# A change to a kernel

A Trainium2 kernel in raw Bass. Each change is traced through the code before it is run; then its result is given, and at the end why.

## The inputs

From the reference program:

~~~python
D_MODEL = 1024
BATCH = 1
SEQ = 512
DEPTH = 1
DEC_BATCH = 1
DEC_SEQ = 512
PAST_LEN = 128
GRID_W = 64
EPS = 1e-6
SSD_HEAD_DIM = 64
D_INNER = D_MODEL // 2
SSD_HEADS = D_INNER // SSD_HEAD_DIM
SSD_GROUPS = 2
SSD_STATE = 64
SSD_CHUNK = 128
CONV_W = 4
CONV_LEFT = (CONV_W - 1) // 2
CONV_CH = D_INNER + 2 * SSD_GROUPS * SSD_STATE
DT_MIN = 0.001
DT_MAX = 0.1
NA_HEADS = 4
NA_HEAD_DIM = D_MODEL // 16
NA_WIDTH = NA_HEADS * NA_HEAD_DIM
NA_MAX_KH = 8
NA_KW = 16
POOL_WINDOWS = (2, 4, 8, 16)
POOL_GROUPS = 4
POOL_WIDTH = D_MODEL - D_INNER - NA_WIDTH
POOL_GROUP_DIM = POOL_WIDTH // POOL_GROUPS
D_MIX = D_INNER + NA_WIDTH + POOL_WIDTH
D_IN = D_INNER + CONV_CH + 2 * SSD_HEADS + 3 * NA_WIDTH + POOL_WIDTH
SPLIT_POINTS = (D_INNER, D_INNER + CONV_CH, D_INNER + CONV_CH + 2 * SSD_HEADS, D_INNER + CONV_CH + 2 * SSD_HEADS + NA_WIDTH, D_INNER + CONV_CH + 2 * SSD_HEADS + 2 * NA_WIDTH, D_INNER + CONV_CH + 2 * SSD_HEADS + 3 * NA_WIDTH)
N_MEM = 256
~~~

The reference program's inputs, by name, type and shape:

~~~text
x_prompt: float32 [1, 512, 1024]
x_sample: float32 [1, 512, 1024]
mem_prompt: float32 [1, 256, 1024]
mem_sample: float32 [1, 256, 1024]
norm_mix: float32 [1, 1024]
w_in: float32 [1, 1024, 2320]
conv_w: float32 [1, 4, 768]
conv_b: float32 [1, 768]
dt_bias: float32 [1, 2, 8]
a_log: float32 [1, 2, 8]
d_skip: float32 [1, 8]
ssd_norm: float32 [1, 512]
na_q_norm: float32 [1, 64]
na_k_norm: float32 [1, 64]
na_rpb: float32 [1, 4, 15, 31]
pool_w: float32 [1, 4, 64, 64]
pool_scale: float32 [1, 256]
w_out: float32 [1, 1024, 1024]
norm_xa: float32 [1, 1024]
norm_mem: float32 [1, 1024]
w_xq: float32 [1, 1024, 512]
w_xkv: float32 [1, 1024, 1024]
xq_norm: float32 [1, 128]
xk_norm: float32 [1, 128]
w_xo: float32 [1, 512, 1024]
norm_ffn: float32 [1, 1024]
w_router_group: float32 [1, 1024, 4]
b_router_group: float32 [1, 4]
w_router_expert: float32 [1, 1024, 32]
b_router_expert: float32 [1, 32]
w_e_gate: float32 [1, 32, 1024, 256]
w_e_up: float32 [1, 32, 1024, 256]
w_e_down: float32 [1, 32, 256, 1024]
~~~

## The kernel

This version passes the check below. Parts that the changes do not touch are left out, as marked.

~~~python
from contextlib import ExitStack
import concourse.bass as bass
import numpy as np
from concourse import mybir
F32 = mybir.dt.float32
F32R = mybir.dt.float32r
F16 = mybir.dt.float16
BF16 = mybir.dt.bfloat16
I32 = mybir.dt.int32
U32 = mybir.dt.uint32
ALU = mybir.AluOpType
ACT = mybir.ActivationFunctionType
AX_X = mybir.AxisListType.X
P = 128
D = 1024
KT = D // P
SEQS = 2
T = 512
TPS = T // P
NT = SEQS * TPS
# ... lines 21 to 32 left out
NG, EPG, NE = 4, 8, 32
DE = 256
NO = (2 * NT * P - 1) // P
# ... lines 36 to 38 left out
N_RAW = 2
# ... lines 40 to 46 left out
def timeline():
# ... lines 48 to 51 left out
    def spread(main, *others):
        n, out = len(main), []
        for i, step in enumerate(main):
# ... lines 55 to 130 left out
    return tl + [("place",)]
# ... lines 132 to 140 left out
def bank_uses(step):
    kind = step[0]
    if kind == "conv" or kind in ("vc", "vt", "dtp", "z", "mv", "hn1", "dt", "sback", "sout", "router", "dtt", "out", "rank", "place"):
# ... lines 144 to 172 left out
class Plan:
    def __init__(self):
        self.tl = timeline()
        self.place = {}
        self.nth = {}
        seen = {}
        for step in self.tl:
# ... lines 180 to 182 left out
            for j in range(bank_uses(step)):
                n = len(self.place)
                self.place[step, j] = n
        self.use_at = {n: k for k, n in self.place.items()}
        self.free_no, count = {}, [0] * N_BANKS
        for n in range(len(self.place)):
# ... lines 189 to 201 left out
        self.raw_no = {r: i for i, r in enumerate(self.raws)}
        self.ht = [x for x in self.tl if (x[0] == "hT" and x[1] != "ffn") or x[0] == "mixT"]
        self.ht_no = {x: i for i, x in enumerate(self.ht)}
        self.hs = [x for x in self.tl if x[0] == "hT" or x[0] == "mixT"]
        self.hs_no = {x: i for i, x in enumerate(self.hs)}
# ... lines 207 to 235 left out
def encoder_layer(nc, dram, out):
# ... lines 237 to 239 left out
    with ctx:
        def sem(name):
            return ctx.enter_context(nc.semaphore(name))
# ... lines 243 to 248 left out
        r_ps = ctx.enter_context(nc.psum_tensor("r_ps", [P, 512], F32))
# ... lines 250 to 253 left out
        px_dram = nc.dram_tensor("partial_rows", (NT * P, D), F32).ap()
# ... lines 255 to 276 left out
        qT = carve(2, T)
        kT = carve(2, T)
        v_sb = carve(TPS, NA_H * NA_D)
        cacc = carve(2, T)
        assert taken[0] == TPS * D
        xs = carve(TPS, D_INNER)
        bT = carve(T)
        cT = carve(T)
# ... lines 285 to 289 left out
        hTh = sb("hTh", [P, KT, T], F32R)
        hTl = sb("hTl", [P, KT, T], F32R)
# ... lines 292 to 296 left out
        sqb = sb("sqb", [P, 512])
# ... lines 298 to 301 left out
        prob = sb("prob", [P, 4, 256])
# ... lines 303 to 322 left out
        def sm(name, shape, dt=F32):
            return mix_stack.enter_context(nc.sbuf_tensor(name, shape, dt))
        nao = sm("nao", [P, 2, T])
        bias_in = sm("bias_in", [P, 2, 2, ROWS, 32])
        bias_ed = sm("bias_ed", [P, 2, 2, ROWS, 16])
        cth = sm("cth", [P, T])
        up = sm("up", [P, T + 16])
        wa = sm("wa", [P, T + 16])
        wb = sm("wb", [P, T + 16])
# ... lines 332 to 378 left out
        gi8 = sb("gi8", [P, NT, 8], U32)
        em8 = sb("em8", [P, NT, 8])
        ei8 = sb("ei8", [P, NT, 8], U32)
        r_pen = sb("r_pen", [P, NG])
        r_ix = sb("r_ix", [P, 1])
        eix = sb("eix", [P, NT, 2])
        r_e = sb("r_e", [P, NE])
        r_both1 = sb("r_both1", [P, 2, NE])
        rk = sb("rk", [P, 2, NT])
        assert nc.sbuf_base <= LIMIT
        stk.close()
        oneh_p = nc.alloc_sbuf_tensor_at("oneh_p", [P, 2 * NT, P], BF16, offset=at["raw0"])
# ... lines 391 to 393 left out
        def se(name, shape, base, off=0, dt=F32):
            return nc.alloc_sbuf_tensor_at(name, shape, dt, offset=at[base] + off)
        K4 = 4096
        g_place = ("Wh0", "Wl0", "hTh", "hTl")
        egr = [se(f"egr{i}", [P, 2, KT, DE], b) for i, b in enumerate(g_place)]
        egl = [se(f"egl{i}", [P, 2, KT, DE], b, 0, F32R) for i, b in enumerate(g_place)]
        edr = [se(f"edr{i}", [P, 2, D], "xkT", 2 * K4 * i) for i in range(3)]
        edl = [se(f"edl{i}", [P, 2, D], "xkT", 2 * K4 * i, F32R) for i in range(3)]
        ghi = [se(f"ghi{i}", [P, 2, KT, DE], "x_sb", 4 * K4 * i, F32R) for i in range(2)]
        dhi = [se("dhi0", [P, 2, D], "Wl1", 0, F32R), se("dhi1", [P, 2, D], "raw0", 0, F32R)]
        xgH = [se(f"xgH{i}", [P, KT, P], "Wh1", 2 * K4 * i, F32R) for i in range(2)]
        xgL = [se(f"xgL{i}", [P, KT, P], "Wh1", 2 * K4 * i + K4, F32R) for i in range(2)]
        xg = [se("xg0", [P, D], "Wl1", 2 * K4), se("xg1", [P, D], "Wl1", 3 * K4), se("xg2", [P, D], "probT")]
        pg = [se(f"pg{i}", [P, D], b) for i, b in enumerate(("xn", "gain", "sqb", "prob"))]
        small = [at["xkT"] + 6 * K4]
        def sw(name, shape, dt=F32):
            t = nc.alloc_sbuf_tensor_at(name, shape, dt, offset=small[0])
            small[0] += -(-int(np.prod(shape[1:])) * (2 if dt == BF16 else 4) // 32) * 32
            assert small[0] <= at["router_b"]
            return t
        eth = sw("eth", [P, DE])
        ehb = sw("ehb", [P, DE])
# ... lines 416 to 422 stand in the diff
        hrow = sw("hrow", [P, NE])
        hrow1 = sw("hrow1", [P, NE])
# ... lines 425 to 451 stand in the diff
        cnt_done = sem("cnt_done")
        csum_done = sem("csum_done")
        slots_done = sem("slots_done")
        ids_done = sem("ids_done")
        g_in = sem("g_in")
        g_exp = sem("g_exp")
# ... lines 458 to 463 stand in the diff
        ed_ld = [sem(f"ed_ld{i}") for i in range(3)]
        ghi_done = sem("ghi_done")
        dhi_done = sem("dhi_done")
        glo_done = sem("glo_done")
        dlo_done = sem("dlo_done")
        g_used = sem("g_used")
        d_used = sem("d_used")
        xg_ld = [sem(f"xg_ld{i}") for i in range(3)]
        pg_ld = [sem(f"pg_ld{i}") for i in range(4)]
        xg_full = sem("xg_full")
        xg_high = sem("xg_high")
        xg_low = sem("xg_low")
        th_done = sem("th_done")
        hb_done = sem("hb_done")
        hb_full = sem("hb_full")
# ... lines 479 to 485 stand in the diff
        f_row = sem("f_row")
        anchored = sem("anchored")
        f_ld = [sem(f"f_ld{j}") for j in range(3)]
        f_v = sem("f_v")
        f_a = sem("f_a")
        f_pe = sem("f_pe")
        def expert(n):
            return n % NG * EPG + n // NG
        def further(eng, body, first=None):
            eng.wait_ge(count_done, 1)
            count = eng.value_load(ovi[0:1, NO:NO + 1], min_val=0, max_val=NO)
            with eng.If(count > 0):
                if first is not None:
                    first()
                with eng.Fori(0, NO) as b:
# ... lines 501 to 558 left out
        def pb(step, j=0):
            return bank[plan.place[step, j] % N_BANKS]
        def wait_full(eng, step, j=0):
            n = plan.place[step, j]
            eng.wait_ge(full[n % N_BANKS], n // N_BANKS + 1)
        def wait_released(eng, step, j=0):
# ... lines 565 to 567 left out
            else:
                n = plan.place[step, j]
                eng.wait_ge(free[n % N_BANKS], plan.free_no[step, j])
        def take(pe, step, j=0):
            n = plan.place[step, j]
# ... lines 573 to 575 left out
        def is_full(step, j=0):
            return full[plan.place[step, j] % N_BANKS]
        def is_free(step, j=0):
            return free[plan.place[step, j] % N_BANKS]
# ... lines 580 to 647 left out
        def _(sp):
            def released_raw(r):
                step = plan.raws[r]
                if step[0] == "w":
                    sp.wait_ge(w_low, 1 + nth(*step))
                elif step[0] == "norm":
                    sp.wait_ge(xn_done, 1 + nth(*step))
                else:
                    sp.wait_ge(low, 2 * plan.ht_no[step] + 2)
            for step in plan.loads:
                if step[0] == "xld":
                    i = step[1]
                    if i == 0:
                        wait_released(sp, ("nav", 1, 3))
                        wait_released(sp, ("convT", 1, 3))
                    elif i == TPS:
                        sp.wait_ge(ssd_st[SEQS - 1], 16 * TPS)
                    sp.dma_start(x_sb[:, i, :], dram["x"][i // TPS][0][(i % TPS) * P:(i % TPS + 1) * P, :])\
# ... lines 666 to 671 left out
                done = raw_full[r % N_RAW]
                if step[0] == "w":
                    u, q = step[1], step[2]
                    if u < 10 and u % 5 == U_BCU:
# ... lines 676 to 678 left out
                        sp.dma_start(v[:, :, 0:256], w[:, :, c:c + 256]).then_inc(done, 16)
                        sp.dma_start(v[:, :, 256:512], w[:, :, OFF_U:OFF_U + 256]).then_inc(done, 16)
                    elif u < 10 and u % 5 == U_V:
                        w = dram["w_in"][0][2 * q * P:(2 * q + 2) * P, :].rearrange("(k p) n -> p k n", p=P)
                        v = slot[:, :].rearrange("p (k n) -> p k n", k=2)
                        sp.dma_start(v[:, :, 0:256], w[:, :, OFF_V:OFF_V + 256]).then_inc(done, 16)
                        sp.dma_start(v[:, :, 256:272], w[:, :, OFF_DT:OFF_DT + 16]).then_inc(done, 16)
                    elif u == U_XO:
                        for a in range(2):
                            sp.dma_start(slot[:, a * 512:(a + 1) * 512],
                                         dram["w_xo"][0][q * P:(q + 1) * P, a * 512:(a + 1) * 512]).then_inc(done, 16)
                    else:
                        name, c0, n = col_range(u)
                        for a in range(2):
                            k = 2 * q + a
                            sp.dma_start(slot[:, a * 512:(a + 1) * 512],
                                         dram[name][0][k * P:(k + 1) * P, c0:c0 + n]).then_inc(done, 16)
                else:
                    i = step[2]
                    if step[0] == "mixT":
                        if i % TPS == 0:
                            sp.wait_ge(ssd_st[i // TPS], 16 * TPS)
                            sp.wait_ge(nao_st[i // TPS], 16 * 2)
                            sp.wait_ge(po_st[i // TPS], 16 * 2)
# ... lines 703 to 707 left out
                    for a in range(2):
                        sp.dma_start(slot[:, a * 512:(a + 1) * 512], src[:, a * 512:(a + 1) * 512]).then_inc(done, 16)
            def load_piece(e, to, j, done):
                w = dram[("w_e_gate", "w_e_up", "w_e_down")[j]][0]
                w = w[e] if isinstance(e, int) else w[bass.ds(e, 1)].rearrange("o d n -> (o d) n")
                to = to[:, j, :, :] if j < 2 else to[:, :, :]
                sp.dma_start(to, w.rearrange("(p k) n -> p k n", p=P)).then_inc(done, 16)
            def load_in(n):
                if n > 3:
                    sp.wait_ge(g_used, n - 3)
                for j in range(2):
                    load_piece(expert(n), egr[n % 4], j, eg_ld[n % 4][j])
            def load_down(n):
                if n == 0:
                    wait_full(sp, ("xs1", NT - 1), 1)
                    wait_released(sp, ("xs1", NT - 1), 1)
                elif n == 1:
                    wait_full(sp, ("xav", NT - 1))
                elif n == 2:
                    wait_full(sp, ("router", NT - 1))
                else:
                    sp.wait_ge(d_used, n - 2)
                load_piece(expert(n), edr[n % 3], 2, ed_ld[n % 3])
            wait_full(sp, ("hn1", "xq", NT - 1))
            for n in range(4):
                load_in(n)
            for n in range(3):
                load_down(n)
            for n in range(4, NE):
# ... lines 737 to 742 stand in the diff
            def more(b):
                e = sp.value_load(ovi[0:1, bass.ds(b, 1)], min_val=0, max_val=NE - 1)
                sp.wait_ge(d_used, b + NE)
                for j in range(3):
                    load_piece(e, egr[0] if j < 2 else edr[0], j, f_ld[j])
            further(sp, more, more_first)
        @block.tensor
        def _(pe):
            def three(dst, ah, al, bh, bl, first, last):
                pe.matmul(dst, ah, bh, start=first, stop=False)
# ... lines 753 to 780 left out
            for step in TL:
# ... lines 782 to 839 left out
                elif kind == "uT":
                    m = step[2]
                    pe.wait_ge(u_win, 1 + nth(*step))
                    for j in range(2):
                        b = take(pe, step, j)
                        r = slice(64 * j, 64 * j + 64)
                        pe.matmul(b[r, :], pw_sb[r, m, :], up[r, 8:T + 8], start=True, stop=True)\
                            .then_inc(is_full(step, j), 1)
                elif kind == "dt":
                    pe.wait_ge(dt_v, 4 * nth(*step) + 2)
                    b = take(pe, step)
                    for dr in range(2):
                        for j, a in enumerate((laH, laL)):
                            pe.matmul(b[:, dr * 32:dr * 32 + 32].rearrange("p (c h) -> p c h", c=TPS),
                                      tri_r[:, dr, :], a[:, :, dr * 8:dr * 8 + 8], start=j == 0, stop=j == 1)
                    for j, a in enumerate((laH, laL)):
# ... lines 856 to 864 left out
                elif kind == "sdec":
# ... lines 866 to 873 left out
                    for dr in range(2):
                        for hh in range(2):
                            b = take(pe, step, 2 + 2 * dr + hh)
                            for h in range(4):
                                e = dr * 8 + hh * 4 + h
                                for j, a in enumerate((laH, laL)):
# ... lines 880 to 937 left out
                elif kind == "na2":
# ... lines 939 to 942 left out
                    for half in range(n_bk):
                        b = take(pe, step, half)
                        for j in range(4):
                            if m < 3:
                                h, blk = divmod(4 * half + j, 2)
                                src = prob[:, h, blk * P:(blk + 1) * P]
                            else:
                                src = prob[:, j, 0:P]
# ... lines 951 to 998 left out
                elif kind == "xs2":
                    i = step[1]
                    pe.wait_ge(prob_done, 1 + sm_no(2, i))
                    for half in range(2):
                        b = take(pe, step, half)
                        for j in range(4):
                            h, kt = divmod(4 * half + j, 2)
                            last = pe.transpose(b[:, j * P:(j + 1) * P], prob[:, h, kt * P:(kt + 1) * P], ident[:, :])
# ... lines 1007 to 1051 left out
                elif kind == "place":
                    pe.wait_ge(slots_done, NT)
                    b = take(pe, step)
                    for j in range(2 * NT):
                        last = pe.matmul(b[:, 0:2 * NE].rearrange("p (a b) -> p a b", a=2), oneh_p[:, j, :],
                                         idv[:, j // NT, j % NT, :, :], start=j == 0, stop=j == 2 * NT - 1)
                    last.then_inc(is_full(step), 1)
            for n in range(len(plan.place) - N_BANKS, len(plan.place)):
# ... lines 1060 to 1085 left out
            def down(n):
                pe.wait_ge(hb_low, n + 1)
                pe.wait_ge(dlo_done, n + 1)
                if n:
                    pe.wait_ge(ey_done, n)
                lo = edl[n % 3]
                for half in range(2):
                    c = slice(half * 512, half * 512 + 512)
                    for k in range(2):
                        last = three(y_ps[:, c], hbH[:, k, :], hbL[:, k, :], dhi[n % 2][:, k, c], lo[:, k, c], k == 0,
                                     k == 1)
                last.then_inc(d_used, 1)
            turn_rows(0)
            gate_up(0)
# ... lines 1100 to 1106 stand in the diff
                turn_hidden(n - 1)
                if n + 1 < NE:
                    turn_rows(n + 1)
                gate_up(n)
                down(n - 1)
            turn_hidden(NE - 1)
            down(NE - 1)
            def more_first():
# ... lines 1115 to 1121 stand in the diff
                pe.wait_ge(ey_done, NE)
            def more(b):
                pe.wait_ge(f_row, 32 * b + 32)
                for k in range(KT):
                    last = pe.transpose(xg_ps[:, k * P:(k + 1) * P], xg[0][:, k:D:KT], ident[:, :])
                last.then_inc(f_pe, 1)
                pe.wait_ge(f_v, 5 * b + 2)
                for k in range(KT):
                    last = three(gu_ps[0][:, :].rearrange("p (a n) -> p a n", a=2), xgH[0][:, k, :], xgL[0][:, k, :],
                                 ghi[0][:, :, k, :], egl[0][:, :, k, :], k == 0, k == KT - 1)
                last.then_inc(f_pe, 1)
# ... lines 1133 to 1146 left out
        def _(act):
            chain = [0]
            def link(ins):
                chain[0] += 1
                ins.then_inc(a_chain, 1)
                act.wait_ge(a_chain, chain[0])
# ... lines 1153 to 1156 left out
            def row(ap, count, offset=0):
                return bass.AP(ap.tensor, offset, [[0, P], [1, count]])
# ... lines 1159 to 1182 left out
            for step in TL:
# ... lines 1184 to 1202 left out
                elif kind == "norm":
# ... lines 1204 to 1220 left out
                    if st == "ffn":
                        act.dma_start(px_dram[i * P:(i + 1) * P, :], x_sb[:, i, :]).then_inc(x_st[i], 16)
# ... lines 1223 to 1245 left out
                elif kind == "hn1":
# ... lines 1247 to 1252 left out
                    act.activation(sqb[:, :], pb(step)[:, :], ACT.Square).then_inc(hsq, 1)
# ... lines 1254 to 1299 left out
                elif kind == "u":
# ... lines 1301 to 1306 left out
                    copy(up[:, 8:T + 8], pb(step)[:, :]).then_inc(is_free(step), 1)
                elif kind == "z":
# ... lines 1309 to 1313 left out
                    act.activation(sqb[:, :], pb(step)[:, :], ACT.Tanh, scale=0.5).then_inc(zt_done, 1)
# ... lines 1315 to 1341 left out
                elif kind in ("na1", "xs1"):
# ... lines 1343 to 1347 left out
                    for j in range(4):
                        src = pb(step, j // 2)[:, (j % 2) * 256:(j % 2) * 256 + 256] if kind == "xs1" else prob[:, j, 0:w]
                        ins = act.activation(prob[:, j, 0:w], src, ACT.Exp, bias=nmx[:, j:j + 1],
# ... lines 1351 to 1428 left out
        def _(dve):
            chain = [0]
            def link(ins):
                chain[0] += 1
                ins.then_inc(s_chain, 1)
                dve.wait_ge(s_chain, chain[0])
            tt, ts, stt = dve.tensor_tensor, dve.tensor_scalar, dve.scalar_tensor_tensor
            dve.wait_ge(first_ld, 16 * N_FIRST)
            def derive_constants():
                dve.wait_ge(const_ld, 16 * N_CONST)
                dve.tensor_copy(tri_r[:, :, :], tri_in).then_inc(init, 1)
                ts(ones_r[:, :], ident[:, :], 0.0, 1.0, ALU.mult, ALU.add).then_inc(init, 1)
                ts(g_na[:, 0:1], g_na[:, 0:1], NA_D ** -0.5, None, ALU.mult).then_inc(init, 1)
                ts(g_xa[:, 0:1], g_xa[:, 0:1], XA_D ** -0.5, None, ALU.mult).then_inc(init, 1)
                ts(cwh[:, :, :], cw[:, :, :], 0.5, None, ALU.mult).then_inc(init, 1)
                ts(cbh[:, :], cb[:, :], 0.5, None, ALU.mult).then_inc(init, 1)
# ... lines 1445 to 1448 left out
                ts(a_row[:, :], a_row[:, :], -1.0, None, ALU.mult).then_inc(init, 1)
# ... lines 1450 to 1455 left out
            def normalise(step):
# ... lines 1457 to 1462 left out
                tt(prob[:, :, 0:w], prob[:, :, 0:w], per_head(prs[:, :], w), ALU.mult).then_inc(prob_done, 1)
# ... lines 1464 to 1467 left out
            for step in TL:
# ... lines 1469 to 1483 left out
                elif kind == "norm":
# ... lines 1485 to 1491 left out
                    stt(to[:, :], src, rs[:, k:k + 1], g[:, :], ALU.mult, ALU.mult).then_inc(xn_done, 1)
# ... lines 1493 to 1501 left out
                elif kind == "hn1":
# ... lines 1503 to 1507 left out
                    dve.tensor_reduce(hss[:, 0:g], heads(sqb[:, :], g), AX_X, ALU.add).then_inc(hsum, 1)
# ... lines 1509 to 1519 left out
                elif kind == "hn3":
# ... lines 1521 to 1524 left out
                    if st == "qk":
                        for pair in range(2):
                            q = b[:, pair * P:(pair + 1) * P].rearrange("p (r c) -> p r c", r=2)
                            r0 = 2 * (i % TPS)
                            ts(qT[:, pair, 0:384].rearrange("p (m r c) -> p r m c", m=3, r=ROWS)[:, r0:r0 + 2, :, :],
                               q[:, :, 8:56].rearrange("p r (m c) -> p r m c", m=3), g_na[:, 0:1], None, ALU.mult)
                            for side in range(2):
                                at = 384 + 64 * side + 8 * r0
                                ts(qT[:, pair, at:at + 16].rearrange("p (r c) -> p r c", r=2),
                                   q[:, :, 56 * side:56 * side + 8], g_na[:, 0:1], None, ALU.mult)
                        ts(kT[:, :, c], b[:, 256:512].rearrange("p (a t) -> p a t", a=2), g_na[:, 1:2], None,
                           ALU.mult).then_inc(is_free(step), 1)
                    elif st == "mk":
                        wait_na_pool(dve)
                        ts(xkT[:, :, c], b[:, :].rearrange("p (a t) -> p a t", a=4), g_xa[:, 1:2], None, ALU.mult)\
                            .then_inc(is_free(step), 1)
                    else:
                        ts(xqT[:, :, :], b[:, :].rearrange("p (a t) -> p a t", a=4), g_xa[:, 0:1], None, ALU.mult)\
                            .then_inc(is_free(step), 1)
                elif kind == "conv":
# ... lines 1545 to 1551 left out
                    link(ts(acc, b[:, :], cwh[:, m, 1:2], cbh[:, m:m + 1], ALU.mult, ALU.add))
                    for j, sh in ((0, -1), (2, 1), (3, 2)):
                        to = slice(max(0, -sh), T - max(0, sh))
                        frm = slice(max(0, sh), T - max(0, -sh))
                        ins = stt(acc[:, to], b[:, frm], cwh[:, m, j:j + 1], acc[:, to], ALU.mult, ALU.add)
# ... lines 1557 to 1561 left out
                    stt(dst, cth[:, :], 1.0, cacc[:, k % 2, :], ALU.add, ALU.mult).then_inc(conv_out, 1)
                elif kind == "z":
# ... lines 1564 to 1567 left out
                    stt(zg[:, :], sqb[:, :], 1.0, pb(step)[:, :], ALU.add, ALU.mult).then_inc(zg_done, 1)
                elif kind == "uT":
                    s, m = step[1], step[2]
                    for j in range(2):
                        r = slice(64 * j, 64 * j + 64)
                        wait_full(dve, step, j)
                        ts(wa[r, 0:T], pb(step, j)[r, :], p_scale[r, m:m + 1], None, ALU.mult)\
                            .then_inc(is_free(step, j), 1)
                elif kind == "dtv":
# ... lines 1577 to 1581 left out
                    stt(dt2[:, :, :], dt1[:, :, :], -1.0, dt1[:, :, :], ALU.mult, ALU.max).then_inc(dt_v, 1)
                    dve.wait_ge(dt_a, 2 * k + 1)
                    link(stt(dts[:, :, :], dt1[:, :, :], 0.0, dts[:, :, :], ALU.max, ALU.add))
# ... lines 1585 to 1587 left out
                elif kind == "dt":
# ... lines 1589 to 1595 left out
                    ts(ncs[:, :, :, :], cs[:, :, :, :], -1.0, None, ALU.mult)
# ... lines 1597 to 1603 left out
                elif kind in ("sback", "sy"):
# ... lines 1605 to 1643 left out
                    if kind == "sy":
# ... lines 1645 to 1650 left out
                        for g in range(SSD_G):
                            r = slice(256 * g, 256 * g + 256)
                            ins = ts(y2[:, r], y1[:, r], yrs[:, g:g + 1], None, ALU.mult)
# ... lines 1654 to 1681 left out
                elif kind == "sout":
# ... lines 1683 to 1685 left out
                    for j in range(4):
                        ins = ts(y1[:, j * P:(j + 1) * P], pb(step)[:, j * P:(j + 1) * P], ssd_g[:, j:j + 1], None, ALU.mult)
                    ins.then_inc(is_free(step), 1)
                elif kind == "na1":
# ... lines 1690 to 1693 left out
                    for par in range(2):
                        wait_full(dve, step, par)
                        for pair in range(2):
                            dst = prob[:, 2 * par + pair, 0:w]
# ... lines 1698 to 1707 left out
                    link(dve.tensor_reduce(mx[:, :], prob[:, :, 0:w], AX_X, ALU.max))
                    ts(nmx[:, :], mx[:, :], -1.0, None, ALU.mult).then_inc(max_done, 1)
                    normalise(step)
                elif kind == "xs1":
# ... lines 1712 to 1716 left out
                    ts(nmx[:, :], mx[:, :], -1.0, None, ALU.mult).then_inc(max_done, 1)
# ... lines 1718 to 1756 left out
                elif kind == "router":
# ... lines 1758 to 1761 left out
                    if i == 0:
                        ts(tri_b[:, :], iota_p[:, :], token0[:, 0:1], None, ALU.is_gt)
                        ts(ones_b[:, :], iota_p[:, :], 0.0, 1.0, ALU.mult, ALU.add)
# ... lines 1765 to 1767 left out
                elif kind == "topk":
# ... lines 1769 to 1773 left out
                    link(ts(r_pen[:, :], iota_e[:, 0:NG], r_ix[:, 0:1], NEG, ALU.not_equal, ALU.mult))
# ... lines 1775 to 1778 left out
                    link(dve.tensor_copy(eix[:, i, :], ei8[:, i, 0:2]))
                    for c in range(2):
                        ins = ts(oh[:, c, i, :], iota_e[:, :], eix[:, i, c:c + 1], None, ALU.is_equal)
# ... lines 1782 to 1786 left out
                    ts(idv[:, :, i, 0, :], oh[:, :, i, :], token1[:, 0:1], None, ALU.mult)
                    ts(idv[:, :, i, 1, :], oh[:, :, i, :], float(i), None, ALU.mult)
                elif kind == "slots":
# ... lines 1790 to 1795 left out
                    link(dve.tensor_reduce(rk[:, :, i], r_both1[:, :, :], AX_X, ALU.add))
                    for c in range(2):
                        ins = ts(oneh_p[:, c * NT + i, :], iota_p[:, :], rk[:, c, i:i + 1], None, ALU.is_equal)
                    ins.then_inc(slots_done, 1)
                elif kind == "place":
# ... lines 1801 to 1803 left out
                    ts(hrow2[:, :], r_id[:, 0, :], 0.0, 5000.0, ALU.is_equal, ALU.mult)
                    link(stt(hrow[:, :], r_id[:, 1, :], float(P), r_id[:, 0, :], ALU.mult, ALU.add))
                    stt(idh[:, :], hrow[:, :], -1.0, hrow2[:, :], ALU.add, ALU.add).then_inc(ids_done, 1)
                    stt(hrow1[:, :], hrow[:, :], -1.0, hrow2[:, :], ALU.add, ALU.add).then_inc(is_free(step), 1)
# ... lines 1808 to 1811 left out
            wait_released(dve, ("place",))
# ... lines 1813 to 1823 left out
                    .then_inc(dlo_done, 1)
            def hidden(n):
                dve.wait_ge(th_done, n + 1)
                if n:
                    dve.wait_ge(hb_full, n)
                b = gu_ps[n % 2]
                tt(ehb[:, :], eth[:, :], b[:, DE:2 * DE], ALU.mult).then_inc(hb_done, 1)
            def hidden_low(n):
                dve.wait_ge(hb_high, n + 1)
                tt(hbL[:, :, :], hb_ps[:, 0:2 * P].rearrange("p (a b) -> p a b", a=2), hbH[:, :, :].bitcast(F32),
# ... lines 1834 to 1839 stand in the diff
                    .then_inc(ey_done, 1)
            def gate_values():
                dve.wait_ge(g_exp, 1)
                link(dve.tensor_reduce(r_t[:, 2, :], r_g[:, :, :], AX_X, ALU.add))
                link(ts(r_t[:, 3, :], r_t[:, 1, :], 1.0, None, ALU.add))
                link(tt(r_t[:, 2, :], r_t[:, 2, :], r_t[:, 3, :], ALU.mult))
                link(dve.reciprocal(r_t[:, 3, :], r_t[:, 2, :]))
                link(tt(gates[:, 1, :], r_t[:, 3, :], r_t[:, 1, :], ALU.mult))
                link(dve.tensor_copy(gates[:, 0, :], r_t[:, 3, :]))
                link(dve.tensor_copy(gsp[:, 0, :, :], gates[:, :, :]))
# ... lines 1850 to 1876 stand in the diff
                link(ts(dst, dst, ROUND, 0.0, ALU.subtract, ALU.max))
            def counts():
                dve.memset(ov[:, 2, :], 1.0)
                link(ts(n_e[:, :], r_ps[:, 4 * NE:5 * NE], 1.0, None, ALU.subtract))
                whole_blocks(ov[:, 0, :], n_e[:, :])
                link(dve.tensor_tensor_scan(ov[:, 1, :], ov[:, 2, :], ov[:, 0, :], 0.0, ALU.mult, ALU.add))
                link(tt(ov[:, 3, :], ov[:, 1, :], ov[:, 0, :], ALU.subtract))
                dve.tensor_copy(ovi[:, NO:NO + 1], ov[:, 1, NE - 1:NE]).then_inc(count_done, 1)
            gate_low(0, 1)
            down_low(0)
# ... lines 1887 to 1893 left out
            down_low(1)
            for n in range(1, NE):
                hidden_low(n - 1)
                if n + 1 < NE:
                    rows_low(n + 1)
                    gate_low(n + 1, 0)
                    gate_low(n + 1, 1)
                hidden(n)
                add_rows(n - 1)
                if n + 1 < NE:
# ... lines 1904 to 1914 stand in the diff
                link(tt(ov3[:, 0, :, :], ov3[:, 0, :, :], along(iota_e[:, 0:NE], NO), ALU.mult))
                link(dve.tensor_reduce(ovx[:, :], ov3[:, 0, :, :], AX_X, ALU.add))
                link(dve.tensor_copy(ovi[:, 0:NO], ovx[:, :]))
                link(tt(r_both[:, :, :, :], oh[:, :, :, :],
                        ov[:, 3, :].unsqueeze(1).unsqueeze(1).to_broadcast([P, 2, NT, NE]), ALU.mult))
                link(dve.tensor_reduce(pos[:, 0, :, :], r_both[:, :, :, :], AX_X, ALU.add))
                whole_blocks(pos[:, 1, :, :], rk[:, :, :])
                link(stt(pos[:, 2, :, :], pos[:, 1, :, :], -float(P), rk[:, :, :], ALU.mult, ALU.add))
                link(ts(pos[:, 3, :, :], pos[:, 1, :, :], 0.5, 1000.0, ALU.is_lt, ALU.mult))
                link(tt(pos[:, 0, :, :], pos[:, 0, :, :], pos[:, 3, :, :], ALU.add))
                link(stt(pos[:, 0, :, :], pos[:, 1, :, :], -1.0, pos[:, 0, :, :], ALU.add, ALU.add))
                flat = lambda v: v.rearrange("p c t -> p (c t)")
                link(tt(oneh_p[:, :, :], along(iota_p[:, :], 2 * NT), over(flat(pos[:, 2, :, :]), P), ALU.is_equal))
                oh_o = r_both[:, :, :, 0:NO + 1].rearrange("p c t e -> p (c t) e")
                link(tt(oh_o, along(iota_e[:, 0:NO + 1], 2 * NT), over(flat(pos[:, 0, :, :]), NO + 1), ALU.is_equal))
                for c in range(2):
# ... lines 1931 to 1959 stand in the diff
                dve.wait_ge(f_a, 4 * b + 2)
                tt(xgL[0][:, :, :].rearrange("p a b -> p (a b)"), xg_ps[:, :],
                   xgH[0][:, :, :].rearrange("p a b -> p (a b)").bitcast(F32), ALU.subtract).then_inc(f_v, 1)
                dve.wait_ge(f_a, 4 * b + 3)
                tt(ehb[:, :], eth[:, :], gu_ps[0][:, DE:2 * DE], ALU.mult).then_inc(f_v, 1)
                dve.wait_ge(f_a, 4 * b + 4)
                tt(hbL[:, :, :], hb_ps[:, 0:2 * P].rearrange("p (a b) -> p a b", a=2), hbH[:, :, :].bitcast(F32),
                   ALU.subtract).then_inc(f_v, 1)
                dve.wait_ge(d_used, b + NE + 1)
                stt(pg[0][:, :], y_ps[:, :], fgate[:, 0:1], pg[0][:, :], ALU.mult, ALU.add).then_inc(f_v, 1)
            further(dve, more, more_first)
        @block.gpsimd
        def _(pool):
            chain = [0]
            def link(ins):
                chain[0] += 1
                ins.then_inc(p_chain, 1)
                pool.wait_ge(p_chain, chain[0])
# ... lines 1978 to 1990 left out
            for step in TL:
# ... lines 1992 to 1998 left out
                elif kind == "gain":
# ... lines 2000 to 2003 left out
                    pool.dma_start(NORMED[step[1]][1][:, :], bass.AP(dram[name].tensor, 0, [[0, P], [1, D]])).then_inc(gain_ld[step[1]], 16)
                    if step[1] == "ffn":
# ... lines 2006 to 2016 left out
                        for w, b_, o, m in parts:
                            pool.dma_start(router_w[:, :, o:o + m], dram[w][0].rearrange("(k p) n -> p k n", p=P))\
                                .then_inc(router_ld, 16)
                            pool.dma_start(router_b[:, o:o + m], bass.AP(dram[b_].tensor, 0, [[0, P], [1, m]]))\
# ... lines 2021 to 2036 left out
                elif kind == "u":
# ... lines 2038 to 2041 left out
                    n = T + 16
# ... lines 2043 to 2051 left out
                    for j, w in enumerate((wa, wb)):
                        r = slice(64 * j, 64 * j + 64)
                        pool.tensor_scalar(w[r, 16:T], w[r, 16:T], p_inv[r, m, 0:1], None, ALU.mult)
                        pool.tensor_tensor(w[r, 8:16], w[r, 8:16], p_inv[r, m, 1:9], ALU.mult)
                        link(pool.tensor_tensor(w[r, T:T + 8], w[r, T:T + 8], p_inv[r, m, 9:17], ALU.mult))
                    for j, w in enumerate((wa, wb)):
                        r = slice(64 * j, 64 * j + 64)
                        ins = pool.tensor_tensor(up[r, 8:T + 8], w[r, 8:T + 8], up[r, 8:T + 8], ALU.subtract)
                    ins.then_inc(u_win, 1)
                elif kind == "uT":
# ... lines 2062 to 2064 left out
                    pool.dma_start(mix_dram[s * TPS:(s + 1) * TPS, :, 6 + m, :].rearrange("c p t -> p c t"),
                                   wa[:, 0:T].rearrange("p (c t) -> p c t", c=TPS)).then_inc(po_st[s], 16)
# ... lines 2067 to 2105 left out
            last_row, last_half = pool.to_reg(NT * P - 1), pool.to_reg(T - 1)
            def fetch(to, table, idx, bound):
                return pool.indirect_dma_start(out=to, out_offset=None, in_=table,
                                               in_offset=bass.IndirectOffsetOnAxis(ap=idx, axis=0),
                                               bounds_check=bound, oob_is_err=False)
            def spread_rows(table, idx, frm, bound):
                return pool.indirect_dma_start(out=table, out_offset=bass.IndirectOffsetOnAxis(ap=idx, axis=0), in_=frm,
                                               in_offset=None, bounds_check=bound, oob_is_err=False)
            def gather_rows(n):
                e = expert(n)
                if n > 2:
                    pool.wait_ge(xg_full, 2 * n - 4)
                fetch(xg[n % 3][:, :], hn_dram, idh[:, e:e + 1], last_row).then_inc(xg_ld[n % 3], 16)
# ... lines 2119 to 2133 stand in the diff
            for i in range(NT):
                pool.wait_ge(x_st[i], 16)
            gather_rows(2)
# ... lines 2137 to 2155 stand in the diff
                pool.wait_ge(f_id, b + 1)
                pool.wait_ge(anchored, 3 * b + 1)
                pool.tensor_tensor(anchor[:, :], token0[:, 0:1], token1[:, 0:1], ALU.add).then_inc(anchored, 1)
                fetch(xg[0][:, :], hn_dram, fid[0][:, 0:1], last_row).then_inc(f_row, 16)
                fetch(pg[0][:, :], px_dram, fid[0][:, 0:1], last_row).then_inc(f_row, 16)
# ... lines 2161 to 2170 stand in the diff
def constants():
    tri = np.triu(np.ones((P, P), np.float32))
    inv = np.zeros((P, 2, 17), np.float32)
    for m in range(2):
        for j in range(2):
            w = 2 << (2 * m + j)
            t = np.concatenate([np.arange(8), np.arange(T - 8, T)])
            count = np.minimum(t + w // 2, T) - np.maximum(t - w // 2, 0)
            inv[64 * j:64 * j + 64, m, 0] = 1.0 / w
            inv[64 * j:64 * j + 64, m, 1:] = 1.0 / count
    key, qc = np.arange(2 * NA_KW)[None, :], (np.arange(P) % NA_KW)[:, None]
    mask = np.where((key >= qc) & (key < qc + NA_KW), 0.0, NEG).astype(np.float32)
    return {"c_mask": mask, "c_ident": np.eye(P, dtype=np.float32), "c_tri": np.stack([tri, tri.T]), "c_inv": inv}
def layouts(inputs):
    by_p = lambda a: a.reshape(-1, P).T
# ... lines 2186 to 2203 left out
def kernel(**inputs):
# ... lines 2205 to 2214 left out
    outs = [nc.dram_tensor(n, (1, T, D), F32, kind="ExternalOutput").ap() for n in ("y_prompt", "y_sample")]
# ... lines 2216 to 2220 left out
~~~

## The check

Each version is built for the chip and then run in the instruction-level simulator with its race detector on. The run must end, and the outputs must be finite and agree with the reference within bounds. A version can fail by a data race, a semaphore race, a deadlock, NaN or inf, wrong values, a read of memory that it has not written, or a refusal by the build. The simulator fills memory that was never written with NaN and refuses most reads of bytes that still belong to an earlier tile.

## Change 1, to the kernel above

~~~diff
--- before.py
+++ after.py
@@ -416,7 +416,6 @@
         hbH = sw("hbH", [P, 2, P], F32R)
         hbL = sw("hbL", [P, 2, P], F32R)
         idh = sw("idh", [P, NE], U32)
-        idf = sw("idf", [P, NE], U32)
         idp = sw("idp", [P, NE], U32)
         ids = sw("ids", [P, NE], U32)
         gate_s = sw("gate_s", [P, NE])
@@ -425,27 +424,25 @@
         hrow2 = sw("hrow2", [P, NE])
         hrow4 = sw("hrow4", [P, NE])
         hrow3 = sw("hrow3", [P, NE])
-        r_w = sw("r_w", [P, 4, NE])
+        r_w = sw("r_w", [P, 3, NE])
         r_id = sw("r_id", [P, 2, NE])
         gates = sw("gates", [P, 2, NT])
-        sec = sw("sec", [P, 2, NT])
         gsp = sw("gsp", [P, 3, 2, NT], BF16)
         g_res = sw("g_res", [P, 2, 2, NT])
-        place4 = sw("place4", [P, 2, NT])
         r_g = sw("r_g", [P, NT, NG])
         r_t = sw("r_t", [P, 4, NT])
         n_e = sw("n_e", [P, NE])
         ov = sw("ov", [P, 4, NE])
         ovi = sw("ovi", [P, NO + 1], I32)
-        idv2 = sw("idv2", [P, 2 * NT, 4, NE], BF16)
+        idv2 = sw("idv2", [P, 2 * NT, 3, NE], BF16)
         ovx = sw("ovx", [P, NO])
         ov3 = se("ov3", [P, 2, NO, NE], "xn", 0)
         r_both = se("r_both", [P, 2, NT, NE], "gain", 0)
         pos = se("pos", [P, 4, 2, NT], "gain", 2048)
-        idv3 = se("idv3", [P, 2 * NT, 6, NO + 1], "sqb", 0, BF16)
-        o_idx = se("o_idx", [P, 5, NO + 1], "prob", 0)
-        o_w = se("o_w", [P, 6, NO + 1], "prob", 512)
-        fid = [se(f"fid{i}", [P, 1], "prob", 1024 + 32 * i, U32) for i in range(4)]
+        idv3 = se("idv3", [P, 2 * NT, 5, NO + 1], "sqb", 0, BF16)
+        o_idx = se("o_idx", [P, 4, NO + 1], "prob", 0)
+        o_w = se("o_w", [P, 5, NO + 1], "prob", 512)
+        fid = [se(f"fid{i}", [P, 1], "prob", 1024 + 32 * i, U32) for i in range(2)]
         anchor = se("anchor", [P, 1], "prob", 1024 + 32 * 4)
         fgate = se("fgate", [P, 1], "prob", 1024 + 32 * 5)
         r_pool = sem("r_pool")
@@ -458,6 +455,7 @@
         vals_done = sem("vals_done")
         vals_full = sem("vals_full")
         meta_done = sem("meta_done")
+        halves_done = sem("halves_done")
         count_done = sem("count_done")
         x_st = [sem(f"x_st{i}") for i in range(NT)]
         eg_ld = [[sem(f"eg_ld{i}{a}") for a in range(2)] for i in range(4)]
@@ -479,7 +477,9 @@
         hb_high = sem("hb_high")
         hb_low = sem("hb_low")
         ey_done = sem("ey_done")
-        out_st = [sem(f"out_st{i}") for i in range(4)]
+        px_st = [sem(f"px_st{i}") for i in range(4)]
+        copied = sem("copied")
+        out_st = sem("out_st")
         o_v = sem("o_v")
         o_pe = sem("o_pe")
         f_id = sem("f_id")
@@ -737,6 +737,11 @@
                 load_in(n)
                 load_down(n - 1)
             load_down(NE - 1)
+            for j in range(4):
+                sp.wait_ge(px_st[j], 16 * (NE // 4 - 1))
+            for i in range(NT):
+                sp.dma_start(out[i // TPS][0][(i % TPS) * P:(i % TPS + 1) * P, :], px_dram[i * P:(i + 1) * P, :])\
+                    .then_inc(copied, 16)
             def more_first():
                 sp.wait_ge(o_v, 1)
                 sp.wait_ge(g_used, NE)
@@ -1100,7 +1105,7 @@
             turn_rows(1)
             pe.wait_ge(vals_done, 1)
             for j in range(2 * NT):
-                pe.matmul(r_ps[:, 0:4 * NE].rearrange("p (a b) -> p a b", a=4), oneh_p[:, j, :], idv2[:, j, :, :],
+                pe.matmul(r_ps[:, 0:3 * NE].rearrange("p (a b) -> p a b", a=3), oneh_p[:, j, :], idv2[:, j, :, :],
                           start=j == 0, stop=j == 2 * NT - 1)
             pe.matmul(r_ps[:, 4 * NE:5 * NE], ones_b[:, :], csum[:, NT, :], start=True, stop=True).then_inc(vals_full, 1)
             for n in range(1, NE):
@@ -1115,7 +1120,7 @@
                 pe.wait_ge(o_v, 1)
                 pe.wait_ge(meta_done, 1)
                 for j in range(2 * NT):
-                    last = pe.matmul(r_ps[:, 0:6 * (NO + 1)].rearrange("p (a b) -> p a b", a=6), oneh_p[:, j, :],
+                    last = pe.matmul(r_ps[:, 0:5 * (NO + 1)].rearrange("p (a b) -> p a b", a=5), oneh_p[:, j, :],
                                      idv3[:, j, :, :], start=j == 0, stop=j == 2 * NT - 1)
                 last.then_inc(o_pe, 1)
                 pe.wait_ge(hb_done, NE)
@@ -1834,6 +1839,8 @@
                    ALU.subtract).then_inc(hb_low, 1)
             def add_rows(n):
                 e = expert(n)
+                if n == 0:
+                    dve.wait_ge(meta_done, 1)
                 dve.wait_ge(d_used, n + 1)
                 dve.wait_ge(pg_ld[n % 4], 16 * (n // 4 + 1))
                 stt(pg[n % 4][:, :], y_ps[:, :], gate_s[:, e:e + 1], pg[n % 4][:, :], ALU.mult, ALU.add)\
@@ -1850,27 +1857,20 @@
                 link(tt(g_res[:, 0, :, :], gates[:, :, :], gsp[:, 0, :, :], ALU.subtract))
                 link(dve.tensor_copy(gsp[:, 1, :, :], g_res[:, 0, :, :]))
                 link(tt(gsp[:, 2, :, :], g_res[:, 0, :, :], gsp[:, 1, :, :], ALU.subtract))
-                link(ts(place4[:, :, :], rk[:, :, :], float(P), 64.0, ALU.is_ge, ALU.mult))
-                link(tt(place4[:, :, :], place4[:, :, :], eix[:, :, :].rearrange("p t c -> p c t"), ALU.add))
-                for c in range(2):
-                    ins = tt(sec[:, c, :], place4[:, c, :], place4[:, 1 - c, :], ALU.is_gt)
-                link(ins)
                 flat = lambda v: v.rearrange("p c t -> p (c t)")
                 oh16 = oh[:, :, :, :].rearrange("p c t e -> p (c t) e")
-                for a, v in enumerate([sec[:, :, :]] + [gsp[:, g, :, :] for g in range(3)]):
+                for a, v in enumerate([gsp[:, g, :, :] for g in range(3)]):
                     ins = tt(idv2[:, :, a, :], oh16, over(flat(v), NE), ALU.mult)
                 ins.then_inc(vals_done, 1)
             def slot_values():
                 dve.wait_ge(vals_full, 1)
-                link(dve.tensor_copy(r_w[:, :, :].rearrange("p a b -> p (a b)"), r_ps[:, 0:4 * NE]))
-                link(tt(gate_s[:, :], r_w[:, 2, :], r_w[:, 3, :], ALU.add))
-                link(tt(gate_s[:, :], gate_s[:, :], r_w[:, 1, :], ALU.add))
-                stt(idf[:, :], r_w[:, 0, :], 5000.0, hrow1[:, :], ALU.mult, ALU.add)
+                link(dve.tensor_copy(r_w[:, :, :].rearrange("p a b -> p (a b)"), r_ps[:, 0:3 * NE]))
+                link(tt(gate_s[:, :], r_w[:, 1, :], r_w[:, 2, :], ALU.add))
+                tt(gate_s[:, :], gate_s[:, :], r_w[:, 0, :], ALU.add).then_inc(meta_done, 1)
+            def half_rows():
+                ts(idp[:, :], hrow1[:, :], 0.0, None, ALU.add)
                 link(ts(hrow4[:, :], hrow1[:, :], float(T), 5000.0, ALU.is_lt, ALU.mult))
-                link(stt(hrow4[:, :], hrow4[:, :], 5000.0 - T, hrow1[:, :], ALU.add, ALU.add))
-                stt(ids[:, :], r_w[:, 0, :], -5000.0, hrow4[:, :], ALU.mult, ALU.add)
-                link(ts(hrow3[:, :], hrow1[:, :], 5000.0, None, ALU.add))
-                stt(idp[:, :], r_w[:, 0, :], -5000.0, hrow3[:, :], ALU.mult, ALU.add).then_inc(meta_done, 1)
+                stt(ids[:, :], hrow4[:, :], -float(T), hrow1[:, :], ALU.add, ALU.add).then_inc(halves_done, 1)
             def whole_blocks(dst, src):
                 link(ts(dst, src, 1.0 / P, 0.5 / P - 0.5, ALU.mult, ALU.add))
                 link(ts(dst, dst, ROUND, None, ALU.add))
@@ -1904,11 +1904,14 @@
                     down_low(n + 1)
                 if n == 2:
                     counts()
+                if n == 3:
+                    half_rows()
             hidden_low(NE - 1)
             add_rows(NE - 1)
             def more_first():
                 for j in range(4):
-                    dve.wait_ge(out_st[j], 48 * (NE // 4))
+                    dve.wait_ge(px_st[j], 16 * (NE // 4))
+                dve.wait_ge(out_st, 16 * 8)
                 link(tt(ov3[:, 0, :, :], over(iota_e[:, 0:NO], NE), along(ov[:, 3, :], NO), ALU.is_ge))
                 link(tt(ov3[:, 1, :, :], over(iota_e[:, 0:NO], NE), along(ov[:, 1, :], NO), ALU.is_lt))
                 link(tt(ov3[:, 0, :, :], ov3[:, 0, :, :], ov3[:, 1, :, :], ALU.mult))
@@ -1931,29 +1934,25 @@
                     s = slice(c * NT, (c + 1) * NT)
                     ts(idv3[:, s, 0, :], oh_o[:, s, :], token1[:, 0:1], None, ALU.mult)
                     tt(idv3[:, s, 1, :], oh_o[:, s, :], over(iota_e[:, 0:NT], NO + 1), ALU.mult)
-                for a, v in enumerate([sec[:, :, :]] + [gsp[:, g, :, :] for g in range(3)]):
+                for a, v in enumerate([gsp[:, g, :, :] for g in range(3)]):
                     ins = tt(idv3[:, :, 2 + a, :], oh_o, over(flat(v), NO + 1), ALU.mult)
                 ins.then_inc(o_v, 1)
                 dve.wait_ge(o_pe, 1)
                 w = NO + 1
-                link(dve.tensor_copy(o_w[:, :, :].rearrange("p a b -> p (a b)"), r_ps[:, 0:6 * w]))
-                place, tile_, second = (o_w[:, a, :] for a in range(3))
+                link(dve.tensor_copy(o_w[:, :, :].rearrange("p a b -> p (a b)"), r_ps[:, 0:5 * w]))
+                place, tile_ = (o_w[:, a, :] for a in range(2))
                 link(ts(o_idx[:, 0, :], place, 0.0, 5000.0, ALU.is_equal, ALU.mult))
                 link(stt(o_idx[:, 0, :], place, -1.0, o_idx[:, 0, :], ALU.add, ALU.add))
                 link(stt(o_idx[:, 0, :], tile_, float(P), o_idx[:, 0, :], ALU.mult, ALU.add))
-                stt(o_idx[:, 1, :], second, 5000.0, o_idx[:, 0, :], ALU.mult, ALU.add)
-                link(ts(ov3[:, 1, 0, 0:w], o_idx[:, 0, :], 5000.0, None, ALU.add))
-                stt(o_idx[:, 2, :], second, -5000.0, ov3[:, 1, 0, 0:w], ALU.mult, ALU.add)
                 link(ts(ov3[:, 1, 1, 0:w], o_idx[:, 0, :], float(T), 5000.0, ALU.is_lt, ALU.mult))
-                link(stt(ov3[:, 1, 1, 0:w], ov3[:, 1, 1, 0:w], 5000.0 - T, o_idx[:, 0, :], ALU.add, ALU.add))
-                stt(o_idx[:, 3, :], second, -5000.0, ov3[:, 1, 1, 0:w], ALU.mult, ALU.add)
-                link(tt(o_idx[:, 4, :], o_w[:, 4, :], o_w[:, 5, :], ALU.add))
-                link(tt(o_idx[:, 4, :], o_idx[:, 4, :], o_w[:, 3, :], ALU.add))
+                link(stt(o_idx[:, 1, :], ov3[:, 1, 1, 0:w], -float(T), o_idx[:, 0, :], ALU.add, ALU.add))
+                link(tt(o_idx[:, 2, :], o_w[:, 3, :], o_w[:, 4, :], ALU.add))
+                link(tt(o_idx[:, 2, :], o_idx[:, 2, :], o_w[:, 2, :], ALU.add))
             def more(b):
-                dve.wait_ge(out_st[0], 48 * b + 48 * (NE // 4))
-                for i in range(4):
+                dve.wait_ge(out_st, 48 * b + 16 * 8)
+                for i in range(2):
                     dve.tensor_copy(fid[i][:, :], o_idx[:, i, bass.ds(b, 1)])
-                dve.tensor_copy(fgate[:, :], o_idx[:, 4, bass.ds(b, 1)]).then_inc(f_id, 1)
+                dve.tensor_copy(fgate[:, :], o_idx[:, 2, bass.ds(b, 1)]).then_inc(f_id, 1)
                 dve.wait_ge(f_a, 4 * b + 1)
                 tt(egl[0][:, :, :, :], egr[0][:, :, :, :], ghi[0][:, :, :, :].bitcast(F32), ALU.subtract)
                 tt(edl[0][:, :, :], edr[0][:, :, :], dhi[0][:, :, :].bitcast(F32), ALU.subtract).then_inc(f_v, 1)
@@ -2119,15 +2118,19 @@
             def gather_sums(n):
                 e = expert(n)
                 if n > 3:
-                    pool.wait_ge(out_st[n % 4], 48 * (n // 4))
+                    pool.wait_ge(px_st[n % 4], 16 * (n // 4))
                 fetch(pg[n % 4][:, :], px_dram, idh[:, e:e + 1], last_row).then_inc(pg_ld[n % 4], 16)
             def store_rows(n):
                 e = expert(n)
                 pool.wait_ge(ey_done, n + 1)
-                done, rows_ = out_st[n % 4], pg[n % 4][:, :]
-                spread_rows(px_dram, idf[:, e:e + 1], rows_, last_row).then_inc(done, 16)
-                spread_rows(out[0][0], idp[:, e:e + 1], rows_, last_half).then_inc(done, 16)
-                spread_rows(out[1][0], ids[:, e:e + 1], rows_, last_half).then_inc(done, 16)
+                spread_rows(px_dram, idh[:, e:e + 1], pg[n % 4][:, :], last_row).then_inc(px_st[n % 4], 16)
+            def out_rows(n):
+                e = expert(n)
+                pool.wait_ge(ey_done, n + 1)
+                pool.wait_ge(copied, 16 * NT)
+                pool.wait_ge(halves_done, 1)
+                spread_rows(out[0][0], idp[:, e:e + 1], pg[n % 4][:, :], last_half).then_inc(out_st, 16)
+                spread_rows(out[1][0], ids[:, e:e + 1], pg[n % 4][:, :], last_half).then_inc(out_st, 16)
             pool.wait_ge(ids_done, 1)
             gather_rows(0)
             gather_rows(1)
@@ -2137,19 +2140,19 @@
             for n in range(4):
                 gather_sums(n)
             gather_rows(3)
-            pool.wait_ge(meta_done, 1)
             for n in range(1, NE):
-                if n > 1:
+                if 1 < n < NE - 2:
                     store_rows(n - 2)
                 if n + 3 < NE:
                     gather_rows(n + 3)
-                if n > 3:
-                    gather_sums(n)
-            store_rows(NE - 2)
-            store_rows(NE - 1)
-            for j in range(4):
-                pool.wait_ge(out_st[j], 48 * (NE // 4))
+                if 2 < n < NE - 1:
+                    gather_sums(n + 1)
+            for n in range(NE - 4, NE):
+                out_rows(n)
+            pool.wait_ge(out_st, 16 * 8)
             def more_first():
+                for n in range(NE - 4, NE):
+                    store_rows(n)
                 pool.wait_ge(o_v, 1)
                 pool.tensor_tensor(anchor[:, :], token0[:, 0:1], token1[:, 0:1], ALU.add).then_inc(anchored, 1)
             def more(b):
@@ -2161,10 +2164,10 @@
                 pool.wait_ge(f_v, 5 * b + 5)
                 pool.wait_ge(anchored, 3 * b + 2)
                 pool.tensor_tensor(anchor[:, :], token0[:, 0:1], token1[:, 0:1], ALU.add).then_inc(anchored, 1)
-                spread_rows(out[0][0], fid[2][:, 0:1], pg[0][:, :], last_half).then_inc(out_st[0], 16)
-                spread_rows(out[1][0], fid[3][:, 0:1], pg[0][:, :], last_half).then_inc(out_st[0], 16)
-                spread_rows(px_dram, fid[1][:, 0:1], pg[0][:, :], last_row).then_inc(out_st[0], 16)
-                pool.wait_ge(out_st[0], 48 * b + 48 * (NE // 4) + 48)
+                spread_rows(px_dram, fid[0][:, 0:1], pg[0][:, :], last_row).then_inc(out_st, 16)
+                spread_rows(out[0][0], fid[0][:, 0:1], pg[0][:, :], last_half).then_inc(out_st, 16)
+                spread_rows(out[1][0], fid[1][:, 0:1], pg[0][:, :], last_half).then_inc(out_st, 16)
+                pool.wait_ge(out_st, 48 * b + 16 * 8 + 48)
                 pool.wait_ge(anchored, 3 * b + 3)
                 pool.tensor_tensor(anchor[:, :], token0[:, 0:1], token1[:, 0:1], ALU.add).then_inc(anchored, 1)
             further(pool, more, more_first)
~~~

### Trace

1. Hunks in order.
   - `idf`, `sec`, `place4` go. `r_w` becomes [P,3,NE], and `idv2`, `idv3`, `o_idx`, `o_w` each lose a plane. `fid` has two tiles.
   - New semaphores are `halves_done`, `px_st[0..3]` and `copied`. `out_st` becomes a single one.
   - SP waits on `px_st`, then copies `px_dram` into `out`, eight DMAs on `copied`.
   - PE: the value matmuls narrow to 3*NE and 5*(NO+1) columns of `r_ps`.
   - DVE: `add_rows(0)` waits `meta_done`. `gate_values` and `slot_values` shrink. `half_rows` makes `idp` and `ids` at n == 3. `more_first` and `more` are re-indexed.
   - Pool: `store_rows` writes only `px_dram`, new `out_rows` writes `out`. The loop bounds, `more_first` and the stores in `more` change.

2. Is the algorithm still right for a token with two experts? `expert(n)` is `n % NG * EPG + n // NG`, so n % 4 is the group. `topk` penalises experts outside the chosen group through `r_pen`, so both experts of a token share n % 4 and lie in one chain through `pg[n % 4]` and `px_st[n % 4]`. Stores for n = 0..27 leave the main loop's contributions of local experts 0..6 in `px_dram`. The copy moves those rows to `out`, and `out_rows(28..31)` overwrites the rows of local expert 7 with `pg`, which was gathered after the earlier stores. Every row of both outputs is written.

3. Pool loop by hand.
   - n=1: `gather_rows(4)` only.
   - n=2: `store_rows(0)` and `gather_rows(5)`.
   - n=3: `store_rows(1)`, `gather_rows(6)`, then `gather_sums(4)`, which waits `px_st[0]` >= 16, met by store 0.
   - n=16: `store_rows(14)`, `gather_rows(19)`, and `gather_sums(17)` waiting `px_st[1]` >= 64. Stores 1, 5, 9 and 13 give exactly 64, and store 13 was issued at n=15.
   - n=29: `store_rows(27)` and `gather_sums(30)`.
   - n=30: `gather_sums(31)` waits `px_st[3]` >= 112, given by stores 3..27.
   - n=31: nothing.

   Sums 4..31 are each fetched once and stores 0..27 are each issued once.

4. Can this order deadlock with DVE? At pool trip n, `store_rows(n - 2)` needs `ey_done` >= n-1, thus `add_rows(n - 2)`, which DVE runs at its trip n-1. That needs `pg_ld` of sum n-2, issued at pool trip n-3 or in the initial four. `gather_rows(n + 3)` waits `xg_full` >= 2n+2, unchanged and in the same position after the store. DVE's rows n+1 were fetched at pool trip n-2. No cycle shows.

5. Do the scatter and gather on `px_dram` collide? At trip n the store n-2 may be in flight beside sum n+1. The store of the same residue, n-3, has been waited for. Store n-2 belongs to another group and therefore to other rows. No two DMAs count on one `px_st` at once, because the gather between them demands the full value. That meets the Trainium skill's DMA page on a shared semaphore.

6. SP's copy waits each `px_st[j]` >= 16 * 7 = 112, so stores 0..27 have landed. The initial rows landed before that, since pool waited `x_st[i]` before any store. Could stores 28..31 change `px_dram` under the copy? They sit in pool's `more_first`, after `pool.wait_ge(copied, 16 * NT)` = 128, the full count of eight DMAs. That same wait orders the copy before the `out` scatters. The copy is DRAM to DRAM, fp32 on both sides, a plain HWDGE transfer. SP has already queued all expert loads of the main loop, so blocking there starves nobody.

7. `out_rows`: eight DMAs on `out_st`, wait `16 * 8` = 128, again the full total. Scatters of different n hit different tokens, and the two halves are different tensors. `pg` is final after `ey_done` >= n+1. Nothing gathers into it afterwards except in `more`.

8. Indices. An empty place gives `hrow1` = 0 - 1 + 5000 = 4999.
   - `idp` = `hrow1`: with bound 511, tokens 512..1023 and 4999 are dropped.
   - `ids`: token 0 gives 5000-512 = 4488, dropped. Token 511 gives 4999, dropped. 512 gives 0, 1023 gives 511, and 4999 gives 4487, dropped.

   All are non-negative and exact in fp32. `hrow1` is written before `wait_released(dve, ("place",))`, and `hrow4` is linked before `ids`. Does `halves_done` cover `idp`? That write precedes a linked instruction on a strict FIFO engine, and the chained wait stands before the signalling one. `idh` is covered by `ids_done`, so dropping pool's `meta_done` wait takes nothing from it.

9. `meta_done`: `add_rows(0)` reads `gate_s`, whose last write carries that increment. It stays safe if `slot_values` is called earlier on DVE. The loop lines around `add_rows` are printed and hold no call, while some lines between `down_low(0)` and `down_low(1)` are left out, so the call's place is not seen. PE's `vals_full` increment stands before its loop and does not need `add_rows(0)`.

10. PSUM. Columns 0..95 are written by the 16-matmul group and 128..159 by the count matmul with start. The later start clears bits, not data, and the first group is complete. DVE reads 0:96 and 128:160, so 96..127 is never read. In the overflow part 5*16 = 80 columns are written and read. PE waits `meta_done` and `o_v`, and `o_v` comes after `counts()` in DVE order. The plane numbering agrees: gates at 0,1,2 of `r_w`, and place, tile, gates at 0,1,2..4 of `o_w`.

11. Overflow. DVE's `more_first` waits `px_st[j]` >= 128 and `out_st` >= 128 before it writes `ov3`, `r_both`, `idv3` and `o_idx` over `pg0..3`. Pool issues stores 28..31 before its own wait on `o_v`, so neither blocks the other. `fetch(pg[0], px_dram, ...)` follows `f_id`, which follows `o_v`. First trip: DVE wants `out_st` >= 128, pool's three stores bring it to 176, and pool waits 176. Trip 1 wants 176. Last trip b=14: DVE 800, pool 848. `fid[0]` serves both the full table and the first half, by its bound. `fid[1]` uses the same `-float(T)` arithmetic as `ids`. `fgate` reads `o_idx` plane 2, inside its four planes.

12. Space. The `sw` region only shrinks, but the tiles after `idf` slide down. `idf` frees 128 bytes and `r_w` another 128, with more past `sec` and `place4`. What older tiles held there, and whether a slid tile is written early, lies in unprinted lines. Three semaphores are added net, and the total cannot be counted here.

13. Weighing. No printed line yields a race, a hang or a wrong index. The riskiest new access is SP's copy from `px_dram` to `out`, beside later scatters of both. It is closed by `sp.wait_ge(px_st[j], 16 * (NE // 4 - 1))` on one side and `pool.wait_ge(copied, 16 * NT)` on the other. The remaining doubt is the slid small tiles and the unseen call of `slot_values`. The forecast is a pass.

Verdict before the run: it passes the check (chance of passing: 84 in 100).

### Result

The version passed the check. It also gave the right result on a Trainium2 chip.

## Why change 1 passed

A near version failed with a data race:

~~~text
RaceCondition: Single-core race (core 0)
READ(partial_rows) without proper synchronization with prior op WRITE(partial_rows) that updates px_st0 to 128, but this READ only waited on px_st0 >= 112. Both are SDMA packets (numbered per (queue, engine) ring, over the whole run, in the order their producers registered them): prior is packet #138 on SWDGE queue 0 (qPoolDynamic) engine 2; current is packets on HWDGE queue of SP (qSPDynamicHW) engines 0,1,2,3,4,5,6,7,8,9,10,11,12,13,14,15 (#272 on engine 0): different DMA queues, and nothing but a waited semaphore orders packets across queues. Remedy: wait the earlier DMA's semaphore before  [cut]
[cut]
~~~

From that version to this one:

~~~diff
--- before.py
+++ after.py
@@ -2127,4 +2127,5 @@
             def out_rows(n):
                 e = expert(n)
+                pool.wait_ge(ey_done, n + 1)
                 pool.wait_ge(copied, 16 * NT)
                 pool.wait_ge(halves_done, 1)
@@ -2141,5 +2142,5 @@
             gather_rows(3)
             for n in range(1, NE):
-                if n > 1:
+                if 1 < n < NE - 2:
                     store_rows(n - 2)
                 if n + 3 < NE:
@@ -2148,11 +2149,9 @@
                     gather_sums(n + 1)
             for n in range(NE - 4, NE):
-                if n > NE - 3:
-                    store_rows(n)
                 out_rows(n)
-            for j in range(4):
-                pool.wait_ge(px_st[j], 16 * (NE // 4))
             pool.wait_ge(out_st, 16 * 8)
             def more_first():
+                for n in range(NE - 4, NE):
+                    store_rows(n)
                 pool.wait_ge(o_v, 1)
                 pool.tensor_tensor(anchor[:, :], token0[:, 0:1], token1[:, 0:1], ALU.add).then_inc(anchored, 1)
~~~

The easiest break is SP's bulk copy of `px_dram` into `out`. SP waits `px_st[j]` only for `16 * (NE // 4 - 1)` = 112, seven stores per semaphore, so an eighth store must not start before the copy has finished reading `px_dram`.

The near version allowed one. Its `if n > 1:` ran `store_rows(28)` at n = 30, which takes `px_st[0]` to 128 with no earlier wait on `copied`. The message names that pair: a write of `partial_rows` raising px_st0 to 128, and an SP read that waited only for 112. It also states the rule: only a waited semaphore orders packets on different DMA queues. The Trainium skill's DMA page likewise makes the full completion semaphore the ordering.

Here `if 1 < n < NE - 2:` ends the loop's stores at 27. Stores 28 to 31 stand in `more_first`, behind `pool.wait_ge(copied, 16 * NT)` = 128, all eight copies. The same wait orders the scatters into `out`. With those stores moved, `out_rows` needs its own `pool.wait_ge(ey_done, n + 1)`, which it has. The later gathers in `more` follow DVE's waits for `px_st[j]` >= 128 through `f_id`.

The trace in hindsight. The forecast was right. Step 6 decided it: 112 covers stores 0 to 27, and stores 28 to 31 follow the full `copied` count. Steps 3, 7 and 11 support it, and their counts 64, 112, 128, 176, 800 and 848 recount correctly. Step 2 rests partly on `topk` lines that are left out. Steps 9 and 12 left open the place of the `slot_values` call, the slid small tiles and the semaphore total. The pass shows that the build accepts the semaphores and that neither of the others breaks the checked run. The chip run was also right. Whether the test's inputs enter the overflow path is not shown.

To carry over. When a bulk DMA copy is slipped between scatters into its source, count the stores its semaphore wait covers, and check that every store beyond that count is issued only after the copy's full completion count is waited for.
